# A change to a kernel

A Trainium2 kernel in Tile. Each change is traced through the code before it is run; then its result is given, and at the end why.

## The inputs

From the reference program:

~~~python
D_MODEL = 1024
BATCH = 1
SEQ = 512
DEPTH = 2
N_HEADS = 16
HEAD_DIM = D_MODEL // N_HEADS
N_KV_HEADS = 4
GROUP = N_HEADS // N_KV_HEADS
ROT_DIM = HEAD_DIM // 4
ROPE_THETA = 500000.0
WINDOW = 128
BLOCK = 128
CONV_WIDTH = D_MODEL
CONV_K = 3
D_FF = -(-8 * D_MODEL // (3 * 256)) * 256
Q_W = N_HEADS * HEAD_DIM
KV_W = N_KV_HEADS * HEAD_DIM
IN_COLS = Q_W + 2 * KV_W + 3 * CONV_WIDTH + 2 * D_MODEL
RMS_EPS = 1e-6
NEG_INF = -1e30
kernel_name = "hybrid_gated_swa_shortconv_encoder"
_drawn_inputs = setup_inputs
def setup_inputs(seed: int = 0) -> dict:
    key = jax.random.key(seed)
    ks = jax.random.split(key, 16)
    f32 = jnp.float32
    def nrm(k, shape, fan_in):
        return jax.random.normal(k, shape, f32) * (fan_in ** -0.5)
    def gain(k):
        return 1.0 + 0.05 * jax.random.normal(k, (DEPTH, D_MODEL), f32)
    return {
        "x": jax.random.normal(ks[0], (BATCH, SEQ, D_MODEL), f32),
        "g_pre_mix": gain(ks[1]),
        "w_in": nrm(ks[2], (DEPTH, D_MODEL, IN_COLS), D_MODEL),
        "attn_sink": 0.5 * jax.random.normal(ks[3], (DEPTH, N_HEADS), f32),
        "conv_w": nrm(ks[4], (DEPTH, CONV_K, CONV_WIDTH), CONV_K),
        "w_attn_proj": nrm(ks[5], (DEPTH, Q_W, D_MODEL), Q_W),
        "w_conv_proj": nrm(ks[6], (DEPTH, CONV_WIDTH, D_MODEL), CONV_WIDTH),
        "w_out": nrm(ks[7], (DEPTH, D_MODEL, D_MODEL), D_MODEL),
        "g_post_mix": gain(ks[8]),
        "g_pre_ffn": gain(ks[9]),
        "w_gate": nrm(ks[10], (DEPTH, D_MODEL, D_FF), D_MODEL),
        "w_up": nrm(ks[11], (DEPTH, D_MODEL, D_FF), D_MODEL),
        "w_down": nrm(ks[12], (DEPTH, D_FF, D_MODEL), D_FF),
        "g_post_ffn": gain(ks[13]),
    }
def setup_inputs(seed=0):
    import zlib
    import numpy as np
    out = dict(_drawn_inputs(seed))
    spreads = {}
    factors = {'attn_sink': 8.0}
    for name, (base, spread) in spreads.items():
        noise = np.random.default_rng([zlib.crc32(name.encode()), seed]).standard_normal(out[name].shape)
        drawn = base * np.exp(spread * noise) if base else spread * noise
        out[name] = __import__('jax').numpy.asarray(drawn.astype(out[name].dtype))
    for name, factor in factors.items():
        out[name] = (out[name] * factor).astype(out[name].dtype)
    return out
~~~

## The kernel

This version passes the check below. Parts that the changes do not touch are left out, as marked.

~~~python
from contextlib import ExitStack
import numpy as np
import concourse.bass as bass
import concourse.tile as tile
from concourse import mybir
from concourse.masks import make_identity
from concourse._compat import with_exitstack
F32 = mybir.dt.float32
F32R = mybir.dt.float32r
BF16 = mybir.dt.bfloat16
AF = mybir.ActivationFunctionType
ALU = mybir.AluOpType
P = 128
D = 1024
T = 512
KT = D // P
NT = T // P
DEPTH = 2
HEADS = 16
HD = 64
KV = 4
GROUP = HEADS // KV
ROT = HD // 4
DFF = 2816
FT = DFF // P
EPS = 1e-6
AHEAD = 5
FAR = 8
LEAD = 12
NEG = -1e30
THETA = 500000.0
# ... lines 32 to 54 left out
SWAP = [(i + ROT // 2) % ROT if i < ROT else i for i in range(32)]
@with_exitstack
def encoder(ctx: ExitStack, tc: tile.TileContext, a, out):
    nc = tc.nc
    cp = ctx.enter_context(tc.tile_pool(name="cp", bufs=1))
    wp = ctx.enter_context(tc.tile_pool(name="wp", bufs=1))
    up = ctx.enter_context(tc.tile_pool(name="up", bufs=1))
    sp = ctx.enter_context(tc.tile_pool(name="sp", bufs=1))
    pp = ctx.enter_context(tc.tile_pool(name="pp", bufs=8, space=bass.MemoryType.PSUM))
    E = mybir.EngineType
    def in_order(*engines):
        return tc.manual_schedule(engines=set(engines))
    names = {}
    def nm(s):
        names[s] = names.get(s, -1) + 1
        return f"{s}_{names[s]}"
    def bank():
        return pp.tile([P, 512], F32, tag="bank", name=nm("bank"))
    def unit(shape, dtype=F32R):
        return up.tile(shape, dtype, tag="u4", bufs=22, name=nm("u4"))
    def t4(shape, dtype=F32):
        return sp.tile(shape, dtype, tag="t4", bufs=6, name=nm("t4"))
    def t2(shape, dtype=F32):
        return sp.tile(shape, dtype, tag="t2", bufs=6, name=nm("t2"))
    def small(n, s="sm"):
        return sp.tile([P, n], F32, tag=s, bufs=4, name=nm(s))
    ident = cp.tile([P, P], F32, name="ident")
    make_identity(nc, ident)
    half = cp.tile([P, 1], F32, name="half")
    nc.vector.memset(half, -0.5)
    tab = cp.tile([P, 2 * T + 3 * P], F32, name="tab")
    cos, sin, mask = tab[:, :T], tab[:, T : 2 * T], tab[:, 2 * T :]
    sink = cp.tile([P, DEPTH * HEADS], F32, name="sink")
    cw = cp.tile([P, DEPTH, 3, KT], F32, name="cw")
    cw_rows = sp.tile([DEPTH * 3 * KT, P], F32, tag="t2", bufs=6, name="cw_rows")
    def load_constants():
        nc.sync.dma_start(tab, a["tab"])
        nc.sync.dma_start(sink, a["attn_sink"].rearrange("l h -> (l h)").partition_broadcast(P))
        nc.sync.dma_start(cw_rows, a["conv_w"].rearrange("l j (c p) -> (l j c) p", p=P))
    def taps():
        pt = bank()
        rows = DEPTH * 3 * KT
        nc.tensor.transpose(pt[:, :rows], cw_rows, ident[:rows, :rows])
        nc.vector.tensor_copy(cw.rearrange("p l j c -> p (l j c)"), pt[:, :rows])
    xd = [tc.dram_tile([T, D], F32, name=f"xd{i}") for i in range(2 * DEPTH - 1)]
    def split_w(raw, h, lo, eng=nc.vector):
        nc.scalar.copy(h, raw)
        eng.tensor_tensor(out=lo, in0=raw, in1=h.bitcast(F32), op=ALU.subtract)
    def split_by_dma(h, lo, src):
        nc.scalar.copy(h, src)
        nc.scalar.activation(lo, src, AF.Copy, scale=-1.0)
        nc.gpsimd.dma_start(out=lo.bitcast(F32), in_=src, accum_op=ALU.add)
    def raw_tile():
        return wp.tile([P, 1024], F32, tag="raw", bufs=3, name=nm("raw"))
    def load_cols(w, c0, n, k0=0):
        raw = raw_tile()
        k = 1024 // n
        nc.sync.dma_start(
            raw.rearrange("p (k c) -> p k c", k=k),
            w[k0 * P : (k0 + k) * P, c0 : c0 + n].rearrange("(k p) c -> p k c", p=P),
        )
        return raw
    def hl_tile():
        return wp.tile([P, 2, 512], F32R, tag="hl", bufs=8, name=nm("hl"))
    def split_cols(raw, n):
        tiles = []
        for hf in range(2):
            hl = hl_tile()
            split_w(raw[:, hf * 512 : hf * 512 + 512], hl[:, 0], hl[:, 1])
            tiles.append(hl.rearrange("p a (k c) -> p a k c", c=n))
        per = 512 // n
        return lambda part, k: tiles[k // per][:, part, k % per]
    def w_cols(w, c0):
        return split_cols(load_cols(w, c0, P), P)
    def w_rows(w, k, resident):
        raw = raw_tile()
        nc.sync.dma_start(raw, w[k * P : (k + 1) * P, :])
        halves = []
        for hf in range(2):
            hl = unit([P, 2, 512]) if resident else hl_tile()
            split_w(raw[:, hf * 512 : hf * 512 + 512], hl[:, 0], hl[:, 1])
            halves.append(hl)
        return halves
    def mm3(acc, wh, wl, xh, xl, first, last, goes_on=False):
        nc.tensor.matmul(acc, wh, xl, start=first, stop=False, skip_group_check=goes_on)
        nc.tensor.matmul(acc, wl, xh, start=False, stop=False, skip_group_check=goes_on)
        nc.tensor.matmul(acc, wh, xh, start=False, stop=last, skip_group_check=goes_on)
    def gemm_steps(w, c0, xs):
        hl = w_cols(w, c0)
        acc = bank()
        for k in range(KT):
            mm3(acc, hl(0, k), hl(1, k), xs(k, 0), xs(k, 1), k == 0, k == KT - 1)
            yield
        return acc
    def run(steps):
        while True:
            try:
                next(steps)
            except StopIteration as e:
                return e.value
    def gemm(w, c0, xs):
        return run(gemm_steps(w, c0, xs))
    def gemm_half(accs, hls, xs, h):
        ts = slice(h * 256, h * 256 + 256)
        for acc, hl in zip(accs, hls):
            for k in range(KT):
                mm3(acc[:, ts], hl(0, k), hl(1, k), xs(k, 0)[:, ts], xs(k, 1)[:, ts], k == 0, k == KT - 1)
    def split_to(h, lo, src):
        nc.scalar.copy(h, src)
        nc.vector.tensor_tensor(out=lo, in0=src, in1=h.bitcast(F32), op=ALU.subtract)
    def g_tile(g):
        t = t4([P, D])
        nc.sync.dma_start(t, g.partition_broadcast(P))
        return t
    def rstd(ss):
        v = small(1, "v")
        nc.vector.tensor_scalar(v, ss, EPS, None, op0=ALU.add)
        return inv_sqrt(v)
    def inv_sqrt(v):
        r = small(1, "r")
        nc.gpsimd.tensor_tensor(out=r, in0=v, in1=half, op=ALU.pow)
        return r
    def square_sum(src, n):
        junk = t2([P, n], BF16)
        s = small(1, "ss")
        nc.scalar.activation(junk, src, AF.Square, scale=1.0 / 32.0, accum_out=s)
        return s
    def scale_rows(x, r, g):
        nc.vector.scalar_tensor_tensor(x, x, r, g, op0=ALU.mult, op1=ALU.mult)
    def pre_norm(x, g, xs):
        r = rstd(square_sum(x, D))
        nc.vector.scalar_tensor_tensor(xs, x, r, g, op0=ALU.mult, op1=ALU.mult)
    def turn(t, xs, hT):
        ts = slice(t * P, (t + 1) * P)
        for hf in range(2):
            pt = bank()
            for j in range(4):
                nc.tensor.transpose(
                    pt[:, j * P : (j + 1) * P], xs[:, (4 * hf + j) * P : (4 * hf + j + 1) * P], ident
                )
            ks = slice(4 * hf, 4 * hf + 4)
            split_to(hT[:, 0, ks, ts], hT[:, 1, ks, ts], pt.rearrange("p (k c) -> p k c", k=4))
    def post_norm(accs, x, g, f, store=None):
        cs = [slice(hf * 512, hf * 512 + 512) for hf in range(2)]
        with in_order(E.DVE):
# ... lines 200 to 207 left out
            for c in cs[::-1] if store else [slice(0, D)]:
                nc.vector.scalar_tensor_tensor(x[:, c], f[:, c], r, x[:, c], op0=ALU.mult, op1=ALU.add)
                if store:
                    store(c)
    def down(w, n, keep, act, after, turned, ahead=lambda: None):
        accs = [[bank() for _ in range(2)] for _ in range(NT)]
        def step(t, k, hf, hl, ak):
            ts = slice(t * P, (t + 1) * P)
            mm3(accs[t][hf], ak[0][:, ts], ak[1][:, ts], hl[:, 0], hl[:, 1], k == 0, k == n - 1)
        for k in range(n - keep):
            halves, ak = w_rows(w, k, False), act(k)
            for t in range(NT):
                for hf in range(2):
                    step(t, k, hf, halves[hf], ak)
        kept = [(act(k), w_rows(w, k, True)) for k in range(n - keep, n)]
        ahead()
        for t in range(NT):
            for hf in range(2):
                for i, (ak, halves) in enumerate(kept):
                    step(t, n - keep + i, hf, halves[hf], ak)
                if hf == 0 and t > 1:
                    turned(t - 2)
            after(t, accs[t])
    def h_tile():
        return up.tile([P, 2, KT, T], F32R, tag="h", bufs=1, name=nm("h"))
    def xs_of(hT):
        return lambda k, part: hT[:, part, k, :]
    TH = T // 2
    KH = KT // 2
    def row_of(op, k):
        n = KH // len(op)
        return op[k // n][:, :, k % n]
    def put_parts(op, src, split, cs=slice(0, TH)):
        n = KH // len(op)
        for i, x in enumerate(op):
            split(x[:, 0, :, cs], x[:, 1, :, cs], src[:, i * n : i * n + n])
    class Mixed:
        def __init__(self, hT):
            self.part = {
                (i, j): tuple(hT[:, part, i * KH : i * KH + KH, j * TH : j * TH + TH] for part in range(2))
                for i in range(2) for j in range(2)
            }
            whole = lambda i, j: [hT[:, :, i * KH : i * KH + KH, j * TH : j * TH + TH]]
            self.ops = {1: whole(0, 0), 2: whole(1, 0), 3: whole(1, 1), 7: whole(0, 1)}
        def op(self, p):
            return self.ops[p]
        def sums(self):
            def whole(i, j):
                h, lo = (x.bitcast(F32) for x in self.part[i, j])
                x = t4([P, KH, TH])
                nc.vector.tensor_tensor(out=x, in0=h, in1=lo, op=ALU.add)
                return x
            def put(p, x):
                if p not in self.ops:
                    self.ops[p] = [unit([P, 2, KH // 2, TH]) for _ in range(2)]
                put_parts(self.ops[p], x, split_to)
            x12 = whole(0, 1)
            x11 = whole(0, 0)
            nc.vector.tensor_tensor(out=x11, in0=x11, in1=x12, op=ALU.subtract)
            put(5, x11)
            x22 = whole(1, 1)
            nc.vector.tensor_tensor(out=x12, in0=x22, in1=x12, op=ALU.subtract)
            nc.vector.scalar_tensor_tensor(x22, x22, -1.0, x11, op0=ALU.mult, op1=ALU.subtract)
            put(6, x22)
            put(7, x12)
            x21 = whole(1, 0)
            nc.vector.scalar_tensor_tensor(x21, x22, -1.0, x21, op0=ALU.mult, op1=ALU.subtract)
            put(4, x21)
    class Rights:
        def __init__(self):
            self.h = up.tile([P, 4, 2, KH, TH], F32R, tag="h", bufs=1, name=nm("h"))
            self.ops = {p: [self.h[:, i]] for i, p in enumerate((1, 2, 3, 5))}
            self.x = {}
        def op(self, p):
            if p not in self.ops:
                self.ops[p] = [unit([P, 2, KH // 2, TH]) for _ in range(2)]
            return self.ops[p]
        def full(self, name):
            if name not in self.x:
                self.x[name] = unit([P, KH, TH], F32)
            return self.x[name]
        def turn(self, t, xs):
            cs = slice(t % 2 * P, t % 2 * P + P)
            pts = []
            for hf in range(2):
                pt = bank()
                for j in range(4):
                    nc.tensor.transpose(
                        pt[:, j * P : (j + 1) * P], xs[:, (4 * hf + j) * P : (4 * hf + j + 1) * P], ident
                    )
                pts.append(pt.rearrange("p (k c) -> p k c", k=KH))
            if t < 2:
                for p, name, pt in ((1, "11", pts[0]), (2, "21", pts[1])):
                    x = self.full(name)[:, :, cs]
                    nc.scalar.copy(x, pt)
                    self.put(p, x, cs)
                return
            x11, x22, x12 = (self.full(n)[:, :, cs] for n in ("11", "22", "12"))
            nc.vector.tensor_tensor(out=x11, in0=x11, in1=pts[0], op=ALU.subtract)
            self.put(5, x11, cs)
            nc.scalar.copy(x22, pts[1])
            nc.vector.tensor_tensor(out=x12, in0=x22, in1=pts[0], op=ALU.subtract)
        def put(self, p, src, cs):
            put_parts(self.op(p), src, split_by_dma if p in (7, 4) else split_to, cs)
        def sums(self, t):
            cs = slice(t % 2 * P, t % 2 * P + P)
            x11, x21, x22, x12 = (self.full(n)[:, :, cs] for n in ("11", "21", "22", "12"))
            self.put(3, x22, cs)
            nc.vector.scalar_tensor_tensor(x22, x22, -1.0, x11, op0=ALU.mult, op1=ALU.subtract)
            self.put(6, x22, cs)
            self.put(7, x12, cs)
            nc.vector.scalar_tensor_tensor(x21, x22, -1.0, x21, op0=ALU.mult, op1=ALU.subtract)
            self.put(4, x21, cs)
    class Pair:
        wide = False
        by_dma = ()
        def __init__(self, r, w0, c0, w1, c1):
            self.r, self.at = r, ((w0, c0), (w1, c1))
            self.raw, self.hl, self.done, self.halves = [None, None], {}, set(), 0
        def load(self, n, raw):
            self.raw[n] = raw
            w, c = self.at[n]
            nc.sync.dma_start(
                raw.rearrange("p (k c) -> p k c", k=KT), w[:, c : c + P].rearrange("(k p) c -> p k c", p=P)
            )
        def need(self, p):
            if self.raw[0] is None:
                self.load(0, raw_tile())
            if self.raw[1] is None and p not in (2, 1):
                self.load(1, unit([P, 1024], F32))
        def prep(self, p):
            if p in self.done:
                return
            if p == 3:
                self.prep(6)
            self.done.add(p)
            self.need(p)
            l11, l12 = self.raw[0][:, :512], self.raw[0][:, 512:]
            if p not in (2, 1):
                l21, l22 = self.raw[1][:, :512], self.raw[1][:, 512:]
            if p == 5:
                self.sums = [t2([P, 512]) for _ in range(2)]
            add = lambda out, x, y: nc.vector.tensor_tensor(out=out, in0=x, in1=y, op=ALU.add)
            if p == 2:
                src = l12
            elif p == 1:
                src = l11
            elif p == 4:
                src = l22
            elif p == 5:
                src = self.sums[0]
                add(src, l21, l22)
            elif p == 6:
                src = self.sums[1]
                add(src, self.sums[0], l11)
            elif p == 3:
                src = self.sums[0]
                add(src, self.sums[1], l12)
            else:
                src = self.sums[1]
                add(src, l11, l21)
            hl = hl_tile()
            if p in self.by_dma:
                split_by_dma(hl[:, 0], hl[:, 1], src)
            else:
                split_w(src, hl[:, 0], hl[:, 1])
            self.hl[p] = hl.rearrange("p a (k c) -> p a k c", c=P)
        def product(self, p):
            if p in (2, 5) and self.wide:
                acc = bank()
                if p == 2:
                    self.b = acc
                else:
                    self.c = acc
            elif p == 2:
                two = bank()
                self.a, self.b = two[:, :TH], two[:, TH:]
            elif p == 5:
                self.c = bank()[:, :TH]
            elif p == 1:
                if self.wide:
                    self.a = bank()
                self.v = t4([P, 4, TH])
                self.out0, self.out1 = (self.v[:, i : i + 2].rearrange("p a t -> p (a t)") for i in (2, 0))
            acc = self.b if p == 2 else self.c if p in (5, 3) else self.a
            hl, op, new = self.hl.pop(p), self.r.op(p), p in (2, 1, 5)
            for k in range(KH):
                x = row_of(op, k)
                if self.wide:
                    nc.tensor.matmul(
                        acc.rearrange("p (a t) -> p a t", a=2), hl[:, 0, k], x,
                        start=new and k == 0, stop=False, skip_group_check=True,
                    )
                    nc.tensor.matmul(
                        acc[:, :TH], hl[:, 1, k], x[:, 0], start=False, stop=k == KH - 1, skip_group_check=True
                    )
                else:
                    mm3(acc, hl[:, 0, k], hl[:, 1, k], x[:, 0], x[:, 1], new and k == 0, k == KH - 1, not new)
            if p == 2:
                return
            v0, v1, v2, v3 = (self.v[:, i] for i in range(4))
            if p == 1:
                self.total(v0, self.a)
                self.plus(v2, v0, self.b)
            elif p == 5:
                self.total(v1, self.c)
            elif p in (6, 3):
                if p == 6:
                    self.total(v0, self.a)
                self.halves += 1
                if self.halves == 2:
                    self.plus(v3, v0, self.c)
                    self.first()
            elif p == 7:
                if self.wide:
                    nc.vector.tensor_tensor(out=v1, in0=self.a[:, TH:], in1=v1, op=ALU.add)
                nc.vector.scalar_tensor_tensor(v1, self.a[:, :TH], -1.0, v1, op0=ALU.mult, op1=ALU.subtract)
            elif p == 4:
                if self.wide:
                    self.total(v0, self.a)
                    self.a = v0
                self.second()
        def total(self, v, acc):
            if self.wide:
                nc.scalar.copy(v, acc[:, TH:])
                nc.vector.tensor_tensor(out=v, in0=acc[:, :TH], in1=v, op=ALU.add)
            else:
                nc.scalar.copy(v, acc)
        def plus(self, out, x, acc):
            nc.vector.tensor_tensor(out=out, in0=acc[:, :TH], in1=x, op=ALU.add)
            if self.wide:
                nc.vector.tensor_tensor(out=out, in0=acc[:, TH:], in1=out, op=ALU.add)
        def first(self):
            pass
        def second(self):
            pass
    EARLY = 5
    READY = 3
    def orders(n, early):
        after = {1: 2, 6: 1, 7: 6, 4: 7, 3: 5}
        seq, at, opened = [], {}, 0
        def free(i, p):
            before = after.get(p)
            if before is None:
                return True
            if (i, before) not in at:
                return False
            return p == 1 or len(seq) - at[i, before] >= 3
        for i in range(early):
            seq += [(i, 2), (i, 1)]
            at[i, 2], at[i, 1] = len(seq) - 2, len(seq) - 1
        for i, p in ((0, 5), (1, 5)) if early < 3 else ((0, 5), (1, 5), (2, 5), (0, 3), (1, 3)):
            at[i, p] = len(seq)
            seq.append((i, p))
        opened = early
        while len(seq) < 7 * n:
            left = [i for i in range(opened) if (i, 4) not in at]
            pick = next(
                ((i, p) for i in left for p in (5, 6, 3, 7, 4) if (i, p) not in at and free(i, p) and (p != 4 or (i, 3) in at)), None
            )
            if opened < n and (len(left) < 2 or pick is None):
                for p in (2, 1):
                    at[opened, p] = len(seq)
                    seq.append((opened, p))
                opened += 1
                continue
            if pick is None:
                pick = next((i, p) for i in left for p in (5, 6, 3, 7, 4) if (i, p) not in at)
            at[pick] = len(seq)
            seq.append(pick)
        return seq
    def run_pairs(pairs, seq, before=lambda n: None):
        for n, (i, p) in enumerate(seq):
            before(n)
            for j, q in seq[n : n + 2 * AHEAD]:
                pairs[j].need(q)
            for j, q in seq[n : n + FAR]:
                if q in pairs[j].by_dma:
                    pairs[j].prep(q)
            for j, q in seq[n : n + AHEAD]:
                pairs[j].prep(q)
            pairs[i].product(p)
    hT = h_tile()
    g = t4([P, D])
    normed = [t4([P, D]) for _ in range(NT)]
    xsrc = a["x"]
    seq, gate_seq = orders(FT, EARLY), orders(KT, 2)
    for l in range(DEPTH):
        w_in = a["w_in"][l]
        xs = xs_of(hT)
        def rope(acc):
            r1, r2 = t2([P, T]), t2([P, T])
            nc.vector.stream_shuffle(r2, acc, SWAP)
            nc.vector.tensor_tensor(out=r1, in0=acc, in1=cos, op=ALU.mult)
            nc.vector.tensor_tensor(out=r2, in0=r2, in1=sin, op=ALU.mult)
            nc.vector.tensor_tensor(out=r1, in0=r1, in1=r2, op=ALU.add)
            return r1
        lo_p, hi_p = slice(0, HD), slice(HD, P)
        kk = []
        def key_tile(acc):
            kr = rope(acc)
            for own, other in ((lo_p, hi_p), (hi_p, lo_p)):
                u = unit([P, 2, T])
                nc.scalar.copy(u[own, 0], kr[own])
                nc.scalar.copy(u[other, 0], kr[own])
                for to in (own, other):
                    nc.vector.tensor_tensor(out=u[to, 1], in0=kr[own], in1=u[own, 0].bitcast(F32), op=ALU.subtract)
                kk.append(u)
        vv = [unit([P, 2, KV, 2, HD]) for _ in range(2)]
        va = [None] * NT
        def value_product(t, ks=range(KT)):
            if ks[0] == 0:
                va[t] = bank()[:, : KV * HD]
            ts = slice(t * P, (t + 1) * P)
            for k in ks:
                h = hv[k // 4]
                mm3(va[t], xs(k, 0)[:, ts], xs(k, 1)[:, ts], h(0, k % 4), h(1, k % 4), k == 0, k == KT - 1)
        def value_split(t):
            dst = vv[t // 2][:, t % 2]
            split_to(dst[:, :, 0], dst[:, :, 1], va[t].rearrange("p (g d) -> p g d", g=KV))
        def value_tile(t):
            value_product(t)
            value_split(t)
        if l == 0:
            with in_order(E.PE, E.Activation, E.DVE, E.Pool, E.SP):
                idle = bank()
                def warm(n):
                    for _ in range(n):
                        nc.tensor.transpose(idle[:, :P], ident, ident)
                warm(30)
                raws = []
                for t in range(NT):
                    nc.sync.dma_start(normed[t], a["x"][t * P : (t + 1) * P, :])
                    if t == 0:
                        nc.sync.dma_start(g, a["g_pre_mix"][0].partition_broadcast(P))
# ... lines 543 to 589 left out
        for acc in ka:
            key_tile(acc)
        qs = [None] * KT
        def query_tile(n):
            acc = yield from gemm_steps(w_in, Q0 + n * P, xs)
            qr = rope(acc)
            u = unit([P, 2, T])
            for i, (own, other) in enumerate(((lo_p, hi_p), (hi_p, lo_p))):
                nc.scalar.copy(u[own, i], qr[own])
                nc.vector.tensor_tensor(out=u[other, i], in0=qr[own], in1=u[own, i].bitcast(F32), op=ALU.subtract)
            qs[n] = u
        def blocks(b):
            return max(b - 1, 0), min(b + 1, NT - 1)
# ... lines 603 to 645 left out
        def weights(at, n):
            pt = bank()
            for i, p in enumerate(at["p"]):
                nc.tensor.transpose(pt[:, i * P : (i + 1) * P], p[:, n * P : (n + 1) * P], ident)
            hl = t4([P, 2, T], F32R)
            split_to(hl[:, 0], hl[:, 1], pt)
            at["hl"] = hl
        def values(at, n):
# ... lines 654 to 658 left out
            v = vv[kb // 2][:, kb % 2, g].rearrange("p a d -> p (a d)")
            for part in range(2):
                nc.tensor.matmul(
                    o, v, hl[:, 1 - part], start=n == 0 and part == 0, stop=kb == hi_b and part == 1
                )
            if kb < hi_b:
                return
            ov = o.rearrange("p (n i c) -> p n i c", n=2, i=2)
            tmp = t2([P, 2, P])
            r = t2([P, 2, P])
            with in_order(E.Activation, E.DVE):
                nc.scalar.copy(tmp[lo_p], ov[hi_p, :, 0])
                nc.scalar.copy(tmp[hi_p], ov[lo_p, :, 1])
                nc.vector.tensor_tensor(out=r[hi_p], in0=ov[hi_p, :, 1], in1=tmp[hi_p], op=ALU.add)
                nc.vector.tensor_tensor(out=r[lo_p], in0=ov[lo_p, :, 0], in1=tmp[lo_p], op=ALU.add)
            for n in range(2):
                u = qs[2 * g + n]
                split_to(u[:, 0, b * P : (b + 1) * P], u[:, 1, b * P : (b + 1) * P], r[:, n])
        cy = [None] * KT
        held = {}
        def conv_job(c, which):
            if which == 0:
                acc = yield from gemm_steps(w_in, CX0 + c * P, xs)
                cx = t2([P, T])
                nc.scalar.copy(cx, acc)
                held["cx"] = cx
            elif which == 1:
                acc = yield from gemm_steps(w_in, CC0 + c * P, xs)
                u = t2([P, T + 2])
                nc.gpsimd.memset(u[:, 0:1], 0.0)
                nc.gpsimd.memset(u[:, T + 1 : T + 2], 0.0)
                nc.vector.tensor_tensor(out=u[:, 1 : T + 1], in0=acc, in1=held["cx"], op=ALU.mult)
                y = t2([P, T])
                nc.scalar.activation(y, u[:, :T], AF.Copy, scale=cw[:, l, 0, c : c + 1])
                for j in (1, 2):
                    nc.vector.scalar_tensor_tensor(
                        y, u[:, j : j + T], cw[:, l, j, c : c + 1], y, op0=ALU.mult, op1=ALU.add
                    )
                held["y"] = y
            else:
                acc = yield from gemm_steps(w_in, CB0 + c * P, xs)
                y = held["y"]
                nc.vector.tensor_tensor(out=y, in0=acc, in1=y, op=ALU.mult)
                u = unit([P, 2, T])
                split_to(u[:, 0], u[:, 1], y)
                cy[c] = u
        yc = [None] * KT
        def conv_proj(m):
            acc = yield from gemm_steps(a["w_conv_proj"][l], m * P, lambda k, part: cy[k][:, part])
            if m % 2 == 0:
                held["yc"] = unit([P, 2, T], F32)
            yc[m] = held["yc"][:, m % 2]
            nc.scalar.copy(yc[m], acc)
        def products():
            for c in range(KT):
                if 2 + c < KT:
                    yield from query_tile(2 + c)
                for i in range(3):
                    yield from conv_job(c, i)
            for m in range(KT):
                yield from conv_proj(m)
        units = [{"unit": (g, b)} for g in range(KV) for b in range(NT)]
        pieces = [[lambda: scores(units[0], 0)], [lambda: (scores(units[0], 2), softmax(units[0]))], [], [], []]
        behind = None
        for i, at in enumerate(units):
            lo_b, hi_b = blocks(at["unit"][1])
            ahead = units[i + 1] if i + 1 < len(units) else None
            for n in range(hi_b - lo_b + 1):
                first, second = [], []
                if behind:
                    second.append(lambda f=behind: values(*f))
                if ahead and n == 0:
                    first.append(lambda ahead=ahead: scores(ahead, 0))
                second.append(lambda at=at, n=n: weights(at, n))
                if ahead and n == 0:
                    second.append(lambda ahead=ahead: (scores(ahead, 2), softmax(ahead)))
                pieces += [first, second]
                behind = (at, n)
        pieces += [[], [lambda: values(*behind)]]
        for n in range(2):
            run(query_tile(n))
        steps = products()
        total, done = (KT - 2 + 4 * KT) * KT, 0
        for _ in range(LEAD):
            next(steps)
        total -= LEAD
        for i, piece in enumerate(pieces):
            for f in piece:
                f()
            while done * len(pieces) < total * (i + 1):
                next(steps, None)
                done += 1
        run(steps)
        mix, ya = [None] * KT, [None] * KT
        mixed = Mixed(hT)
        class Gates(Pair):
            by_dma = (4,)
            def first(self):
                nc.scalar.activation(self.out0, self.out0, AF.Sigmoid)
                nc.vector.tensor_tensor(out=self.out0, in0=self.out0, in1=ya[self.m], op=ALU.mult)
            def second(self):
                m, out = self.m, self.out1
                nc.scalar.activation(out[:, :TH], self.a, AF.Sigmoid, scale=-1.0)
                nc.scalar.activation(out[:, TH:], out[:, TH:], AF.Sigmoid)
                nc.vector.tensor_tensor(out=out, in0=out, in1=yc[m], op=ALU.mult)
                nc.vector.tensor_tensor(out=out, in0=out, in1=self.out0, op=ALU.add)
                u = unit([P, 2, T])
                split_to(u[:, 0], u[:, 1], out)
                mix[m] = u
        gates = []
        for m in range(KT):
            gates.append(Gates(mixed, w_in, GA0 + m * P, w_in, GB0 + m * P))
            gates[m].m = m
        mixed.sums()
        for m in range(KT):
            acc = gemm(a["w_attn_proj"][l], m * P, lambda k, part: qs[k][:, part])
            if m % 2 == 0:
                held["ya"] = t4([P, 2, T]) if m < KT // 2 else unit([P, 2, T], F32)
            ya[m] = held["ya"][:, m % 2]
            nc.scalar.copy(ya[m], acc)
        run_pairs(gates, gate_seq)
        r = Rights()
        gpo, gpr = g_tile(a["g_post_mix"][l]), g_tile(a["g_pre_ffn"][l])
        src, dst = xsrc, xd[2 * l]
        normed2 = [None] * NT
        def after_mix(t, accs):
            x, f = t4([P, D]), t4([P, D])
            nc.sync.dma_start(x, src[t * P : (t + 1) * P, :])
            post_norm(accs, x, gpo, f)
            nc.sync.dma_start(dst[t * P : (t + 1) * P, :], x)
            pre_norm(x, gpr, f)
            normed2[t] = f
            if t == 1:
                for p in (2, 1):
                    pairs[READY].prep(p)
        act = [None] * FT
        class Gated(Pair):
            def first(self):
                nc.scalar.activation(self.out0, self.out0, AF.Silu)
            def second(self):
                f = self.f
                if f % 2 == 0:
                    held["act"] = unit([P, 2, T], F32)
                out = act[f] = held["act"][:, f % 2]
                nc.vector.scalar_tensor_tensor(
                    out[:, :TH], self.a, -1.0, self.out0[:, :TH], op0=ALU.mult, op1=ALU.mult
                )
                nc.gpsimd.tensor_tensor(out=out[:, TH:], in0=self.v[:, 1], in1=self.out0[:, TH:], op=ALU.mult)
        pairs = []
        for f in range(FT):
            pairs.append(Gated(r, a["w_gate"][l], f * P, a["w_up"][l], f * P))
            pairs[f].f = f
            if READY <= f < EARLY:
                pairs[f].by_dma = (2, 1)
            if f >= EARLY:
                pairs[f].by_dma, pairs[f].wide = (4, 2), True
        def ahead():
            for i in range(READY):
                pairs[i].load(0, raw_tile())
            pairs[0].load(1, unit([P, 1024], F32))
            for i in range(READY, EARLY):
                pairs[i].load(0, unit([P, 1024], F32))
            pairs[1].load(1, unit([P, 1024], F32))
            for i, p in seq[: 2 * READY]:
                pairs[i].prep(p)
        with in_order(E.Pool):
            down(
                a["w_out"][l], KT, 5, lambda k: (mix[k][:, 0], mix[k][:, 1]), after_mix,
                lambda t: r.turn(t, normed2[t]), ahead,
            )
            for p in (2, 1):
                pairs[READY + 1].prep(p)
        xsrc = dst
        def turn_rest(n):
            if n == 1:
                r.turn(2, normed2[2])
                pairs[0].prep(5)
            if n == 2 * EARLY - 2:
                r.turn(3, normed2[3])
                pairs[1].prep(5)
                r.sums(2)
                r.sums(3)
        run_pairs(pairs, seq, turn_rest)
        last = l == DEPTH - 1
        gpo = g_tile(a["g_post_ffn"][l])
        if not last:
            hT = h_tile()
            gpr = g_tile(a["g_pre_mix"][l + 1])
        src, dst = xsrc, out if last else xd[2 * l + 1]
        normed = [None] * NT
        def after_ffn(t, accs):
            x, f = t4([P, D]), t4([P, D])
            nc.sync.dma_start(x, src[t * P : (t + 1) * P, :])
            if last:
                ts = slice(t * P, (t + 1) * P)
                post_norm(accs, x, gpo, f, lambda c: (nc.scalar if c.start else nc.sync).dma_start(dst[ts, c], x[:, c]))
                return
            post_norm(accs, x, gpo, f)
            nc.sync.dma_start(dst[t * P : (t + 1) * P, :], x)
            pre_norm(x, gpr, f)
            normed[t] = f
        def turned(t):
            if not last:
                turn(t, normed[t], hT)
        def parts_of(k):
            u = unit([P, 2, T])
            split_to(u[:, 0], u[:, 1], act[k])
            return u[:, 0], u[:, 1]
        down(a["w_down"][l], FT, 6, parts_of, after_ffn, turned)
        xsrc = dst
_INS = [
    "x", "g_pre_mix", "w_in", "attn_sink", "conv_w", "w_attn_proj", "w_conv_proj", "w_out",
    "g_post_mix", "g_pre_ffn", "w_gate", "w_up", "w_down", "g_post_ffn",
]
def kernel(**inputs):
    import concourse.bacc as bacc
    from concourse.bass_utils import run_bass_kernel_spmd as run
    nc = bacc.Bacc("TRN2", target_bir_lowering=False, num_devices=1)
    arrays, aps = {}, {}
    for name in _INS:
# ... lines 879 to 882 left out
        aps[name] = nc.dram_tensor(f"in_{name}_dram", v.shape, mybir.dt.from_np(v.dtype), kind="ExternalInput").ap()
    tab = shape_constants()
    arrays["tab_dram"] = tab
    aps["tab"] = nc.dram_tensor("tab_dram", tab.shape, F32, kind="ExternalInput").ap()
    out = nc.dram_tensor("out_0_dram", (T, D), F32, kind="ExternalOutput").ap()
# ... lines 888 to 892 left out
~~~

## The check

Each version is built for the chip and then run in the instruction-level simulator with its race detector on. The run must end, and the outputs must be finite and agree with the reference within bounds. A version can fail by a data race, a semaphore race, a deadlock, NaN or inf, wrong values, a read of memory that it has not written, or a refusal by the build. The simulator fills memory that was never written with NaN and refuses most reads of bytes that still belong to an earlier tile. Tile gives a tile its slot at its first write; tiles of one tag take their slots in the order in which the code first writes them, while other ready work may be reordered; a deadlock over slots is found when the kernel is built.

## Change 1, to the kernel above

~~~diff
--- before.py
+++ after.py
@@ -96,6 +96,7 @@
         rows = DEPTH * 3 * KT
         nc.tensor.transpose(pt[:, :rows], cw_rows, ident[:rows, :rows])
         nc.vector.tensor_copy(cw.rearrange("p l j c -> p (l j c)"), pt[:, :rows])
+    ycd = [tc.dram_tile([P, KT, T], F32, name=f"ycd{i}") for i in range(DEPTH)]
     xd = [tc.dram_tile([T, D], F32, name=f"xd{i}") for i in range(2 * DEPTH - 1)]
     def split_w(raw, h, lo, eng=nc.vector):
         nc.scalar.copy(h, raw)
@@ -340,6 +341,8 @@
                 return
             if p == 3:
                 self.prep(6)
+            if p == 7:
+                self.prep(3)
             self.done.add(p)
             self.need(p)
             l11, l12 = self.raw[0][:, :512], self.raw[0][:, 512:]
@@ -443,7 +446,8 @@
             pass
     EARLY = 5
     READY = 3
-    def orders(n, early):
+    SOON = 0
+    def orders(n, early, lag):
         after = {1: 2, 6: 1, 7: 6, 4: 7, 3: 5}
         seq, at, opened = [], {}, 0
         def free(i, p):
@@ -452,7 +456,7 @@
                 return True
             if (i, before) not in at:
                 return False
-            return p == 1 or len(seq) - at[i, before] >= 3
+            return p == 1 or len(seq) - at[i, before] >= lag
         for i in range(early):
             seq += [(i, 2), (i, 1)]
             at[i, 2], at[i, 1] = len(seq) - 2, len(seq) - 1
@@ -465,7 +469,7 @@
             pick = next(
                 ((i, p) for i in left for p in (5, 6, 3, 7, 4) if (i, p) not in at and free(i, p) and (p != 4 or (i, 3) in at)), None
             )
-            if opened < n and (len(left) < 2 or pick is None):
+            if opened < n and (len(left) < (2 if opened == n - 1 else 2) or pick is None):
                 for p in (2, 1):
                     at[opened, p] = len(seq)
                     seq.append((opened, p))
@@ -491,7 +495,11 @@
     g = t4([P, D])
     normed = [t4([P, D]) for _ in range(NT)]
     xsrc = a["x"]
-    seq, gate_seq = orders(FT, EARLY), orders(KT, 2)
+    seq = orders(FT, EARLY, 3)
+    merge_seq = []
+    for n, item in enumerate(orders(KT, 2, 3)):
+        tiles = range(5) if n == 0 else [5 + (n - 6) // 8] if n >= 6 and (n - 6) % 8 == 0 else []
+        merge_seq += [(KT + m, 0) for m in tiles if m < KT] + [item]
     for l in range(DEPTH):
         w_in = a["w_in"][l]
         xs = xs_of(hT)
@@ -702,13 +710,11 @@
                 u = unit([P, 2, T])
                 split_to(u[:, 0], u[:, 1], y)
                 cy[c] = u
-        yc = [None] * KT
         def conv_proj(m):
             acc = yield from gemm_steps(a["w_conv_proj"][l], m * P, lambda k, part: cy[k][:, part])
-            if m % 2 == 0:
-                held["yc"] = unit([P, 2, T], F32)
-            yc[m] = held["yc"][:, m % 2]
-            nc.scalar.copy(yc[m], acc)
+            y = t2([P, T])
+            nc.scalar.copy(y, acc)
+            nc.sync.dma_start(ycd[l][:, m], y)
         def products():
             for c in range(KT):
                 if 2 + c < KT:
@@ -749,10 +755,41 @@
                 next(steps, None)
                 done += 1
         run(steps)
-        mix, ya = [None] * KT, [None] * KT
+        mix, ya, yc = [None] * KT, [None] * KT, [None] * KT
         mixed = Mixed(hT)
+        class Projected:
+            by_dma = ()
+            def __init__(self, m):
+                self.m, self.raw, self.hl = m, None, None
+            def need(self, p):
+                if self.raw is None:
+                    self.raw = load_cols(a["w_attn_proj"][l], self.m * P, P)
+            def prep(self, p):
+                self.need(p)
+                if self.hl is None:
+                    self.hl = split_cols(self.raw, P)
+            def product(self, p):
+                m = self.m
+                if m % 2 == 0:
+                    held["ya"] = unit([P, 2, T], F32)
+                ya[m] = held["ya"][:, m % 2]
+                acc = bank()
+                for k in range(KT):
+                    mm3(acc, self.hl(0, k), self.hl(1, k), qs[k][:, 0], qs[k][:, 1], k == 0, k == KT - 1)
+                nc.scalar.copy(ya[m], acc)
+        def parts_of(x):
+            u = unit([P, 2, T])
+            split_to(u[:, 0], u[:, 1], x)
+            return u[:, 0], u[:, 1]
         class Gates(Pair):
-            by_dma = (4,)
+            by_dma, wide = (4,2), True
+            def product(self, p):
+                super().product(p)
+                m = self.m
+                if p == 2 and m % 2 == 0:
+                    u = unit([P, 2, T], F32)
+                    nc.sync.dma_start(u, ycd[l][:, m : m + 2])
+                    yc[m], yc[m + 1] = u[:, 0], u[:, 1]
             def first(self):
                 nc.scalar.activation(self.out0, self.out0, AF.Sigmoid)
                 nc.vector.tensor_tensor(out=self.out0, in0=self.out0, in1=ya[self.m], op=ALU.mult)
@@ -761,22 +798,20 @@
                 nc.scalar.activation(out[:, :TH], self.a, AF.Sigmoid, scale=-1.0)
                 nc.scalar.activation(out[:, TH:], out[:, TH:], AF.Sigmoid)
                 nc.vector.tensor_tensor(out=out, in0=out, in1=yc[m], op=ALU.mult)
-                nc.vector.tensor_tensor(out=out, in0=out, in1=self.out0, op=ALU.add)
-                u = unit([P, 2, T])
-                split_to(u[:, 0], u[:, 1], out)
-                mix[m] = u
+                if m < SOON:
+                    nc.vector.tensor_tensor(out=out, in0=out, in1=self.out0, op=ALU.add)
+                    mix[m] = parts_of(out)
+                    return
+                if (m - SOON) % 2 == 0:
+                    held["mix"] = unit([P, 2, T], F32)
+                mix[m] = held["mix"][:, (m - SOON) % 2]
+                nc.vector.tensor_tensor(out=mix[m], in0=out, in1=self.out0, op=ALU.add)
         gates = []
         for m in range(KT):
             gates.append(Gates(mixed, w_in, GA0 + m * P, w_in, GB0 + m * P))
             gates[m].m = m
         mixed.sums()
-        for m in range(KT):
-            acc = gemm(a["w_attn_proj"][l], m * P, lambda k, part: qs[k][:, part])
-            if m % 2 == 0:
-                held["ya"] = t4([P, 2, T]) if m < KT // 2 else unit([P, 2, T], F32)
-            ya[m] = held["ya"][:, m % 2]
-            nc.scalar.copy(ya[m], acc)
-        run_pairs(gates, gate_seq)
+        run_pairs(gates + [Projected(m) for m in range(KT)], merge_seq)
         r = Rights()
         gpo, gpr = g_tile(a["g_post_mix"][l]), g_tile(a["g_pre_ffn"][l])
         src, dst = xsrc, xd[2 * l]
@@ -823,7 +858,7 @@
                 pairs[i].prep(p)
         with in_order(E.Pool):
             down(
-                a["w_out"][l], KT, 5, lambda k: (mix[k][:, 0], mix[k][:, 1]), after_mix,
+                a["w_out"][l], KT, 5, lambda k: mix[k] if k < SOON else parts_of(mix[k]), after_mix,
                 lambda t: r.turn(t, normed2[t]), ahead,
             )
             for p in (2, 1):
@@ -860,11 +895,7 @@
         def turned(t):
             if not last:
                 turn(t, normed[t], hT)
-        def parts_of(k):
-            u = unit([P, 2, T])
-            split_to(u[:, 0], u[:, 1], act[k])
-            return u[:, 0], u[:, 1]
-        down(a["w_down"][l], FT, 6, parts_of, after_ffn, turned)
+        down(a["w_down"][l], FT, 6, lambda k: parts_of(act[k]), after_ffn, turned)
         xsrc = dst
 _INS = [
     "x", "g_pre_mix", "w_in", "attn_sink", "conv_w", "w_attn_proj", "w_conv_proj", "w_out",
~~~

### Trace

1. The hunks, in order.
- `ycd`: two DRAM tiles [128, 8, 512] F32.
- `prep`: `if p == 7: self.prep(3)`; touches `sums` (tag t2) and tag hl.
- `orders`: a `lag` argument; `2 if ... else 2` leaves the test as it was; `SOON = 0`.
- `merge_seq` replaces `gate_seq`: entries `(KT + m, 0)` are put among the gate entries.
- `conv_proj`: copies into a t2 tile, then DMA to `ycd[l][:, m]`; four u4 tiles go.
- `Projected`: tags raw, hl, u4 (`ya`) and one bank per product.
- `Gates`: `by_dma = (4,2)`, `wide = True`, a `product` that reloads `ycd` into u4, and `mix` kept as F32 pairs.
- The plain projection loop goes; `down` splits `mix` through `parts_of`.

2. `orders(8, 2, 3)` by hand. Items 0 to 5 are (0,2) (0,1) (1,2) (1,1) (0,5) (1,5). Then come (0,6) 6, (0,3) 7, (1,6) 8, (0,7) 9, (1,3) 10, (1,7) 11, (0,4) 12, (2,2) 13, (2,1) 14, (1,4) 15, (3,2) 16. A middle stretch is (2,7) 22, (3,6) 23, (3,3) 24, (2,4) 25, (4,2) 26. Pair 7 opens at 46, and the list has 56 items.
With the inserted tiles, `merge_seq` positions 0 to 4 are P0 to P4 and 5 to 10 are items 0 to 5. P5 is at 11, P6 at 20 and P7 at 29. The index `KT + m` matches `gates + [Projected(m) ...]`.

3. Is `ya[m]` written before `first` reads it? `first` of pair 0 runs at item 7, after P0. P5 runs before item 6, P6 before item 14 and P7 before item 22, while pair 5 opens only at item 32. `held["ya"]` is made at even m and used at the next odd m, with no other even tile between. Every `ya` has its writer first.

4. Does `prep(3)` ahead of `prep(7)` damage the sums? Form 3 reads `self.sums[1]`, and form 7 overwrites it with `add(src, l11, l21)`. In item order 3 already precedes 7 for the pairs traced, and `done` stops a repeat. The line is a guard, and it orders the overwrite correctly.

5. `ycd` round trip. `nc.sync.dma_start(ycd[l][:, m], y)` writes [128, 512], and `ycd[l][:, m : m + 2]` reads [128, 2, 512] into a unit of that shape. All eight columns are written in `products()`, drained by `run(steps)` before the first gate. Tile tracks the dependency through its DRAM tiles, as it does for `xd`. The Trainium skill says two DMAs on one queue are not ordered and the later must wait on the first's semaphore; Tile emits that wait. `yc[m]` and `yc[m + 1]` are set at form 2 of even m, ahead of both `second` calls. Names and bytes agree.

6. Wide arithmetic. The matmul writes `wh*xh` to columns 0-255 and `wh*xl` to 256-511, which is one 2 KiB bank; the second adds `wl*xh` to the first half. `total` sums the halves. In form 4 `self.a = v0`, and `second` reads it as `out[:, :TH]`, the same bytes, activated in place. Only one matmul per accumulator carries `start`, so no second bit clear falls inside a group. Banks: three per open pair, two pairs, plus one for a projection make 7 of 8. The arithmetic holds.

7. u4 slots (22) at P6, position 20: `qs` 8, Mixed forms 5, 6 and 4 take 6, `ya` 2-3, 4-5 and 6-7 take 3, `yc` takes 2, `mix` 1, and second raw tiles of pairs 2 and 3 take 2. That is 22. The `ya` 0-1 tile is last read by `first` of pair 1 at item 10, and the second raw of pair 1 by `prep(4)` at position 15 through `FAR`. The pool is exactly full, and its releases come from earlier code.

8. Tags raw (3 slots) and hl (8 slots) at n = 0 of `run_pairs(... merge_seq)`.
First loop, `seq[n : n + 2 * AHEAD]`, positions 0 to 9: `need` allocates and loads raw for P0, P1, P2, P3, P4, then G0 for (0,2), then G1 for (1,2). G0 is the sixth raw tile of this phase. With three slots its DMA needs the raw of P0, P1 and P2 to have been released.
Second loop, `seq[n : n + FAR]`, positions 0 to 7: `if q in pairs[j].by_dma`. `Projected.by_dma` is empty, so P0 to P4 are skipped. Position 5 is (0,2) and position 7 is (1,2); 2 is in `(4,2)`. So `pairs[0].prep(2)` and `pairs[1].prep(2)` run now, each doing `hl = hl_tile()` and `split_by_dma(hl[:, 0], hl[:, 1], src)`.
Third loop, `seq[n : n + AHEAD]`, positions 0 to 4: P0 to P4 `prep`, and `split_cols` takes two hl tiles each.
The hl first-write order is therefore G0 form 2, G1 form 2, P0, P0, P1, P1 and so on.

9. Does that order close a cycle with the raw order? The first write of G0's hl is `nc.scalar.copy(h, src)` with `src = l12`, a slice of G0's raw. G0's raw cannot be loaded until raw slots come back from the projections. P0's raw is released only after `split_w` has read it, and `split_w` begins with a first write of P0's hl. Tiles of one tag are first written in code order, so P0's hl write waits for G0's hl write. That write waits for G0's raw, which waits for P0's raw. The cycle is complete.

10. Could an escape exist? Free hl slots do not help, because the order within the tag is what blocks. Older raw tiles, those of the `conv_proj` gemms, were all split in earlier code and add no spare slot beyond three. Nothing else at n = 0 frees raw. G1's form 2 makes the same knot again. With only form 4 in `by_dma` no form 2 would be picked up by `FAR` at n = 0, so the `(4,2)` entry, combined with five projections in front, is what inverts the orders. For `Gated`, form 2 by DMA also occurs, but there the weights tagged raw are requested and prepared without five shorter-lived raw tiles ahead of them. This step stays open to no other schedule.

11. Remaining places. `mix` is F32 and `parts_of` splits it before the matmul, so operand types stay F32R. `parts_of` is defined in the loop body before its uses. `act[k]` is passed by the lambda. The unseen lines of `kernel`, `post_norm`, `scores`, `softmax`, `shape_constants` and `values` do not bear on step 9.

12. Weighing. Values, names, banks and the DRAM round trip hold up; u4 is tight but countable. The only fault found is the crossed first-write order of raw and hl at the first trip of the gate run. It does not depend on timing, and it appears in layer 0 as soon as slots are assigned. The forecast is a deadlock over slots, found when the kernel is built.

Verdict before the run: it deadlocks (chance of passing: 10 in 100).

### Result

The version deadlocked.

~~~text
DeadlockException: Deadlock detected!
Tile raw_47_3290 (needed by I-3291, InstDMACopy from kernel.py::113) is waiting for a slot of tag 'raw' of pool 'wp' (bufs=3); all of that tag's slots are held by raw_44_3284, raw_45_3286, raw_46_3288.
If the tiles on a line above must be live at the same time, raise bufs= for their tag or give some of them another tag.
  line 919, in kernel: with tile.TileContext(nc) as tc:
~~~

## Trying a fix

Step 9 found this cycle. `raw_44`, `raw_45` and `raw_46` belong to P0, P1 and P2; `raw_47` is P3's, waiting ahead of G0's. A repair must give P0 to P4 their `hl` writes before G0's form 2, matching the raw order.

~~~diff
--- before.py
+++ after.py
@@ -759,5 +759,5 @@
         mixed = Mixed(hT)
         class Projected:
-            by_dma = ()
+            by_dma = (0,)
             def __init__(self, m):
                 self.m, self.raw, self.hl = m, None, None
~~~

The `FAR` loop now prepares P0 to P4 before G0 and G1, so raw and `hl` are taken in one order. `Projected.prep` still splits without a DMA. At n = 0 twelve `hl` tiles are asked of 8 slots, and at n = 13 nine, but each wait is for a product whose own tiles are already written. The risk left is u4, which reaches exactly 22 near P6; its releases precede the demand. Chance of passing: 82 in 100.

The patched version passed the check.

The run confirms that the one line removes the deadlock and that u4 fits; it does not test the `hl` order alone, and the patched version was not run on a chip. The patch cures the fault. "must give P0 to P4" is too strong: G0's form 2 needs only P0 to P2 ahead. G0's and G1's form 2 are still prepared at n = 0, now behind P0 to P4. Running the `AHEAD` loop before the `FAR` loop in `run_pairs` would also put P0 to P4 ahead of G0 at n = 0, but that version was not run. Matching `raw_44` to P0 rests partly on left-out lines.

## Why change 1 failed

The rule comes from the check's description: tiles of one tag are first written in code order. So a look-ahead may not write one tag for an item whose source, in another tag, waits for slots of items that it has passed over, when those items free their slots only after writing the first tag themselves.

In the passing kernel the projections ran through `gemm` before `run_pairs(gates, gate_seq)`, and `Gates` had `by_dma = (4,)`, so no form 2 was prepared by the `FAR` loop.

On a chip. The build stops while the instructions are being ordered, so no program exists and nothing reaches a chip.

The trace in hindsight. The forecast of the trace was right. Steps 8 and 9 decided it, and both hold. The item positions in step 2 and the u4 total of 22 in step 7 also recount.

The message confirms the three held raw slots but does not name `hl`, so the `hl` half of the cycle rests on the code; the pass of the patched version agrees with it. The u4 fullness, the `ycd` round trip and the wide sums ran in the patched version and met the check. No deciding step leaned on left-out lines.

To carry over. When work needing several tiles per item is merged into a prefetching sequence, list the first-write order of each tag at the first trip. Check that a look-ahead pass does not write one tag for an item whose source in another tag waits for slots that items it has passed over free only after their own write of the first tag.
